# A change to a kernel

A Trainium2 kernel in raw Bass. Each change is traced through the code before it is run; then its result is given, and at the end why.

## The inputs

From the reference program:

~~~python
D_MODEL = 1024
BATCH = 1
SEQ = 512
DEPTH = 1
DEC_BATCH = 8
DEC_SEQ = 8
PAST_LEN = 4096
PAGE_SIZE = 128
CONV_CH = D_MODEL // 2
CONV_WIDTH = 31
N_HEADS = 8
HEAD_DIM = (D_MODEL // 2) // N_HEADS
ATT_W = N_HEADS * HEAD_DIM
N_IDX_HEADS = 8
IDX_DIM = 64
IDX_TOPK_MAX = 256
Q_BLOCK = 128
N_GROUPS = 4
EXPERTS_PER_GROUP = 8
N_EXPERTS = N_GROUPS * EXPERTS_PER_GROUP
TOP_K_IN_GROUP = 2
D_EXPERT = D_MODEL // 4
PLE_DIM = 256
LN_EPS = 1e-5
DEEPNORM_ALPHA = (2.0 * DEPTH) ** 0.25
DEEPNORM_BETA = (8.0 * DEPTH) ** -0.25
IDX_SCALE = (N_IDX_HEADS * IDX_DIM) ** -0.5
IN_SIZES = (CONV_CH, CONV_CH, ATT_W, ATT_W, ATT_W, N_IDX_HEADS * IDX_DIM, IDX_DIM, N_IDX_HEADS, D_MODEL, D_MODEL)
IN_COLS = sum(IN_SIZES)
IN_SPLITS = tuple(int(c) for c in np.cumsum(IN_SIZES)[:-1])
kernel_name = 'hybrid_conv_dsa_hmoe_deepnorm_step'
~~~

The reference program's inputs, by name, type and shape:

~~~text
x_prompt: float32 [1, 512, 1024]
x_sample: float32 [8, 8, 1024]
cache_k: float32 [1, 320, 128, 8, 64]
cache_v: float32 [1, 320, 128, 8, 64]
cache_kidx: float32 [1, 320, 128, 64]
state_conv: float32 [1, 8, 30, 512]
page_table: int32 [8, 32]
p_prompt: float32 [1, 1, 512, 256]
p_sample: float32 [1, 8, 8, 256]
ln0_g: float32 [1024]
ln0_b: float32 [1024]
w_in: float32 [1, 1024, 5192]
b_gate: float32 [1, 2048]
conv_w: float32 [1, 31, 512]
conv_b: float32 [1, 512]
lnc_g: float32 [1, 512]
lnc_b: float32 [1, 512]
w_conv_out: float32 [1, 512, 1024]
w_attn_out: float32 [1, 512, 1024]
w_o: float32 [1, 1024, 1024]
ln1_g: float32 [1, 1024]
ln1_b: float32 [1, 1024]
w_rg: float32 [1, 1024, 4]
b_rg: float32 [1, 4]
w_re: float32 [1, 1024, 32]
b_re: float32 [1, 32]
w_eg: float32 [1, 32, 1024, 256]
w_eu: float32 [1, 32, 1024, 256]
w_ed: float32 [1, 32, 256, 1024]
w_pg: float32 [1, 1024, 1024]
w_pp: float32 [1, 256, 1024]
ln2_g: float32 [1, 1024]
ln2_b: float32 [1, 1024]
~~~

## The kernel

This version passes the check below. Parts that the changes do not touch are left out, as marked.

~~~python
from contextlib import ExitStack
import numpy as np
import concourse.bass as bass
from concourse import mybir
F32 = mybir.dt.float32
I32 = mybir.dt.int32
U32 = mybir.dt.uint32
ALU = mybir.AluOpType
ACT = mybir.ActivationFunctionType
AX = mybir.AxisListType
P = 128
D = 1024
KC = D // P
NP = 512
NB, NQ = 8, 8
NS = NB * NQ
N = NP + NS
PT = NP // P
TILES = [(t * P, P) for t in range(PT)] + [(NP, NS)]
NT = len(TILES)
H, HD = 8, 64
CC = H * HD // P
CW = 31
PRE = CW - 1
PAGES, PG, NPOOL = 32, 128, 320
# ... lines 26 to 38 left out
ISC = float((H * HD) ** -0.5)
# ... lines 40 to 44 left out
C_A, C_B, C_Q, C_K, C_V, C_QI, C_KI, C_GC, C_GA = 0, 512, 1024, 1536, 2048, 2560, 3072, 3144, 4168
GW = 256
WSLOTS = 3
RING = 4
KXS = 4
KXP = 8
BLK = 64
NOVER = (2 * N - NE) // (BLK + 1)
NBLK = NE + NOVER
# ... lines 54 to 69 left out
    kind, n = BLOCKS[p]
    return n if kind == "base" else NE + n
def constants():
    i = np.arange(P)
    par, h, q = i // 64, (i // 8) % 8, i % 8
    rb, rq = (i // 8) % 8, i % 8
    c = {}
    c["ident"] = np.eye(P)
# ... lines 78 to 85 stand in the diff
    c["qrow"] = np.repeat(i[:, None] == n[None, :], H, 1)
    c["qcol"] = (np.arange(2 * NS - GQ)[None, :] == (NS - GQ + i // 32)[:, None]) & (i[:, None] % 32 < H)
    c["own"] = (i[:, None] % 32) == np.arange(H)[None, :]
    c["bsel"] = ((i // 8)[:, None] == np.arange(8)[None, :])
    c["iota"] = np.broadcast_to(np.arange(64), (P, 64))
# ... lines 91 to 96 left out
    at, col, parts = 0, {}, []
    for k, v in c.items():
        col[k] = (at, v.shape[1])
        at += v.shape[1]
        parts.append(v.astype(np.float32))
    return np.ascontiguousarray(np.concatenate(parts, 1)), col
CONST, CCOL = constants()
UNITS = PT * H
# ... lines 105 to 118 stand in the diff
                jobs += [(kind + "P", g, c), (kind + "S", g, c)]
    jobs += [("ktok", t) for t in range(NT)]
    for g in range(2):
        jobs += [("v", g, t) for t in range(NT)]
    jobs += [("state", s) for s in range(2)]
    for kind in "ba":
# ... lines 125 to 144 left out
    for kind in ("cb", "ab"):
# ... lines 146 to 158 left out
JOBS = schedule()
NUM = {j: n for n, j in enumerate(JOBS)}
def after(*job):
    return NUM[job] + 1
# ... lines 163 to 166 left out
        TNUM[_j] = len(TNUM)
TJOBS = list(TNUM)
TR = 4
TAKEN_AT = {}
# ... lines 171 to 178 stand in the diff
           + [(C_B + g * GW, GW, ("bP", g, 0), ("bS", g, 1)) for g in range(2)]
           + [(C_A + g * GW, GW, ("aP", g, 0), ("aS", g, 1)) for g in range(2)]
           + [(C_GC + g * GW, GW, ("gcP", g, 0), ("gcS", g, 1)) for g in range(4)]
           + [(C_GA + g * GW, GW, ("gaP", g, 0), ("gaS", g, 1)) for g in range(4)]
           + [(g * GW, GW, ("cbP", g, 0), ("cbS", g, 1), "w_conv_out") for g in range(4)]
           + [(g * GW, GW, ("abP", g, 0), ("abS", g, 1), "w_attn_out") for g in range(4)]
           + [(g * GW, GW, ("wo", g, 0), ("wo", g, NT - 1), "w_o") for g in range(4)])
# ... lines 186 to 191 stand in the diff
def program(nc, I, O, S):
    ctx = ExitStack()
    with ctx:
        KB = 256
        arena = ctx.enter_context(nc.sbuf_tensor("arena", [P, 207 * KB + 128], F32))
        top = [0]
        def view(at, shape):
            n = int(np.prod(shape))
            ap = arena[:, at:at + n]
            if len(shape) == 2:
                ap = ap.rearrange("p (a b) -> p a b", b=shape[1])
            elif len(shape) == 3:
                ap = ap.rearrange("p (a b c) -> p a b c", b=shape[1], c=shape[2])
            elif len(shape) == 4:
                ap = ap.rearrange("p (a b c d) -> p a b c d", b=shape[1], c=shape[2], d=shape[3])
            return ap
        def take(*shape):
            at = top[0]
            top[0] += (int(np.prod(shape)) + 7) // 8 * 8
            assert top[0] <= 207 * KB + 128, (shape, top[0] / KB)
            return view(at, shape)
        def sem(name):
            return ctx.enter_context(nc.semaphore(name))
        cst = take(CONST.shape[1])
        C = {k: cst[:, a:a + n] for k, (a, n) in CCOL.items()}
        ident = C["ident"]
# ... lines 218 to 223 left out
        ht_at = top[0]
        hT = take(KC, N)
        wring = take(WSLOTS, KC, GW)
        x_at = top[0]
        mixT = take(KC, N)
# ... lines 229 to 237 stand in the diff
        vtok = take(NT, H * HD)
        qiT = take(CC, NP)
        kiP = take(NP)
        xt = view(q_at, (2, D))
        ht = view(q_at + 2 * D, (2, D))
        lng = view(q_at + 4 * D, (D,))
        lnb = view(q_at + 5 * D, (D,))
        kt_at = top[0]
        ktok = take(2, H * HD)
        qiS = take(NB, H, NQ)
        kiS = take(NS)
        kw = take(NT, 72)
# ... lines 250 to 257 stand in the diff
        wcol = take(NB)
        cvec = take(CC, 34)
        bgate = take(16)
        vals = take(TOPS)
# ... lines 262 to 268 left out
        offs = take(2, NS).bitcast(I32)
        bias = take(KEYS)
        knew = take(CC, NS)
        psm = take(KEYS)
# ... lines 273 to 279 stand in the diff
        osum = tbuf[:, 2]
        newsel = view(work_at, (NQ, TOPS))
# ... lines 282 to 287 stand in the diff
        def kv(g, u):
            return kv_odd[u // 4][:, u % 4, :] if g % 2 else kv_even[:, u, :]
        qz = view(q_at + 2 * CC * N, (NS, CC, H))
        assert NS * CC * H <= PT * H * HD
# ... lines 292 to 308 left out
        rb = region(q_at + 2 * D, b_end)
# ... lines 310 to 357 left out
        PS = [ctx.enter_context(nc.psum_tensor(f"ps{i}", [P, 512], F32)) for i in range(8)]
        const_in = sem("const_in")
        vec_in = sem("vec_in")
        x_in = [sem("x_in0"), sem("x_in1")]
        norm_step = sem("norm_step")
        h_ready = sem("h_ready")
        var_ready = sem("var_ready")
        root_ready = sem("root_ready")
        h_out = [sem("h_out0"), sem("h_out1")]
        w_in_ = [sem(f"w_in{i}") for i in range(WSLOTS)]
        full = sem("full")
        drained = sem("drained")
        pages_in = sem("pages_in")
        kx_in = [sem(f"kx_in{i}") for i in range(KXS)]
        kxi_ready = sem("kxi_ready")
        z_ready = sem("z_ready")
        w2_ready = sem("w2_ready")
        summed = sem("summed")
# ... lines 376 to 378 left out
        glu_ready = sem("glu_ready")
# ... lines 380 to 445 left out
        yt_in = [sem(f"yt_in{i}") for i in range(3)]
        y_ready = sem("y_ready")
        out_done = sem("out_done")
        passed = {e: sem(f"{e}_passed") for e in ("pool", "pe", "act", "dve", "sp")}
# ... lines 450 to 463 stand in the diff
                at, cols = WGROUPS[n][:2]
                if len(WGROUPS[n]) == 4:
                    src = I["w_in"].rearrange("(p k) c -> p k c", k=KC)
                elif WGROUPS[n][4] == "w_pg":
                    src = I["w_pg"].rearrange("(p k) c -> p k c", k=KC)
                else:
                    src = I[WGROUPS[n][4]].rearrange("(k p) c -> p k c", p=P)
                sp.dma_start(wring[:, n % WSLOTS, 0:src.shape[1], 0:cols], src[:, :, at:at + cols]).then_inc(w_in_[n % WSLOTS], 16)
            def load_expert(e):
# ... lines 473 to 494 stand in the diff
                    sp.wait_ge(taken, TAKEN_AT[("abS", 3, 1)])
                    for m in range(n, n + WSLOTS):
                        load_w(m)
                    sp.dma_start(lng1, I["ln1_g"].rearrange("(a d) -> a d", a=1).to_broadcast([P, D])).then_inc(ln_in, 16)
                    sp.dma_start(lnb1, I["ln1_b"].rearrange("(a d) -> a d", a=1).to_broadcast([P, D])).then_inc(ln_in, 16)
                    sp.dma_start(wr, I["w_r"].rearrange("(p k) c -> p k c", k=KC)).then_inc(wr_in, 16)
                    sp.dma_start(br, I["b_r"].rearrange("(a d) -> a d", a=1).to_broadcast([P, NG + NE])).then_inc(wr_in, 16)
                    sp.dma_start(pairid, I["pairid"]).then_inc(wr_in, 16)
                    sp.dma_start(ptok, I["p_prompt"].rearrange("(t p) c -> p t c", p=P)).then_inc(p_in, 16)
                    sp.dma_start(ptoks[0:NS], I["p_sample"]).then_inc(p_in, 16)
                    for e in range(3):
                        load_expert(e)
                    for t, (at, rows) in enumerate(TILES):
                        sp.wait_ge(x1_ready, t + 1)
                        sp.dma_start(S["x1"][at:at + rows, :], hres[0:rows, t, :]).then_inc(x1_out, 16)
                    sp.dma_start(lng1, I["ln2_g"].rearrange("(a d) -> a d", a=1).to_broadcast([P, D])).then_inc(ln2_in, 16)
                    sp.dma_start(lnb1, I["ln2_b"].rearrange("(a d) -> a d", a=1).to_broadcast([P, D])).then_inc(ln2_in, 16)
# ... lines 512 to 516 left out
            def load_y(t):
                at, rows = TILES[t]
                sp.dma_start(ytok[0:rows, t % 3].rearrange("p j d -> p (j d)"),
                             S["ypair"].rearrange("(n j) d -> n (j d)", j=2)[at:at + rows, :]).then_inc(yt_in[t % 3], 16)
# ... lines 521 to 525 left out
            for t in range(NT):
                at, rows = TILES[t]
                sp.wait_ge(y_ready, t + 1)
                sp.dma_start(O["y_p"][at:at + rows, :] if t < PT else O["y_s"], hres[0:rows, t, :]).then_inc(out_done, 16)
# ... lines 530 to 532 left out
            sp.wait_ge(stdone, 16)
            sp.wait_ge(nc_out, 16 * (NB + 1))
            for t in range(2):
                sp.wait_ge(h_out[t], 16 * (3 - t))
            sp.wait_ge(kt_out[0], 48)
# ... lines 538 to 544 stand in the diff
            pl.wait_ge(vpad_ready, 2)
            pl.dma_start(pgi, I["pt_cols"]).then_inc(pages_in, 16)
            pl.wait_ge(pages_in, 16)
            for j in range(KXP):
                nc.gpsimd.tensor_scalar(kxi[:, :, j], pgi, KXP, j, ALU.mult, ALU.add).then_inc(kxi_ready, 1)
            pl.wait_ge(kxi_ready, KXP)
            src = I["cache_kidx"].rearrange("a (j r) d -> (a j) (r d)", j=KXP)
            for i in range(2):
                for j in range(KXP):
                    m = i * KXP + j
# ... lines 555 to 563 stand in the diff
                    pl.wait_ge(pv_done, g - 1)
                for j in range(GQ):
                    for t in range(2):
                        n = g * GQ + j
                        pl.indirect_dma_start(kv(g, 2 * j + t), None, I["kv"],
# ... lines 569 to 571 left out
            pl.wait_ge(full, after("pv", UNITS - 1))
            pl.wait_ge(st_out, 16 * 2 * NT)
            nc.gpsimd.memset(qz, 0.0).then_inc(qz_clear, 1)
            pl.wait_ge(drained, after("cbS", 3, 1))
            for g in range(1, NGR):
                gather_keys(g)
            pl.wait_ge(wr_in, 48)
            nc.gpsimd.memset(fill, 2 * N).then_inc(fill_set, 1)
            pl.wait_ge(fill_set, 1)
            pl.dma_start(S["pairs"].rearrange("(s i) o -> s (i o)", s=BLK), fill[0:BLK]).then_inc(filled, 16)
            pl.wait_ge(filled, 16)
            pl.wait_ge(slots_ready, 2)
# ... lines 584 to 587 left out
            pl.wait_ge(full, after("pT", NT - 1))
            nc.gpsimd.memset(xg, 0.0).then_inc(xg_clear, 1)
            pl.wait_ge(xg_clear, 1)
            pl.wait_ge(scattered, 32 * NT)
            pl.wait_ge(table_ready, 1)
            for h in range(2):
                pl.dma_start(prow[0:NBLK, h, :], S["pairs"].rearrange("(i s) o -> i (s o)", s=BLK)).then_inc(list_in, 16)
            def load_over(i):
                if i:
                    pl.wait_ge(y_full, POS[("over", i - 1)] + 1)
                else:
                    pl.wait_ge(full, after("pp", 3, NT - 1))
# ... lines 600 to 604 left out
            def gather(p):
                if p >= XR:
                    pl.wait_ge(xt_full, p - XR + 1)
                i = block_id(p)
                pl.indirect_dma_start(xg[:, p % XR, :], None, S["x1"].rearrange("n (h d) -> (n h) d", h=2),
                                      bass.IndirectOffsetOnAxis(ap=glist[:, i:i + 1], axis=0),
                                      bounds_check=2 * N - 1, oob_is_err=False).then_inc(xg_in[p % XR], 16)
            def scatter(p):
                i = block_id(p)
                pl.wait_ge(y_act, p + 1)
                pl.indirect_dma_start(S["ypair"].rearrange("n (h d) -> (n h) d", h=2),
                                      bass.IndirectOffsetOnAxis(ap=slist[:, i:i + 1], axis=0), ys[:, p % YR, :], None,
                                      bounds_check=4 * N - 1, oob_is_err=False).then_inc(y_out[p % YR], 16)
            pl.wait_ge(glist_ready, 1)
            pl.wait_ge(x1_out, 16 * NT)
# ... lines 620 to 629 left out
        @block.tensor
        def _(pe):
            def bank(job):
                n = NUM[job]
                if n >= RING:
# ... lines 635 to 642 stand in the diff
                return wring[:, group.slot, :, c0:c1]
            def feature_rows(out, w, a, b):
                for k in range(KC):
                    mm = nc.tensor.matmul(out, w[:, k], hT[:, k, a:b], start=(k == 0), stop=(k == KC - 1))
                return mm
            def token_rows(out, w, t):
                at, rows = TILES[t]
# ... lines 650 to 661 stand in the diff
                pe.wait_ge(qz_ready, 1)
                pe.wait_ge(vpad_ready, 2)
                def turn_keys(g):
                    for j in range(GQ):
# ... lines 666 to 693 left out
                def turn_weights(g):
# ... lines 695 to 699 left out
                    nc.tensor.transpose(PS[7][0:NS, 2 * P:3 * P], psm[:, 2 * P:KEYS], ident).then_inc(bpt_full, 1)
# ... lines 701 to 722 left out
            for job in JOBS:
                kind, a = job[0], job[1:]
                if job == ("abP", 0, 0):
                    sample_attention()
                group(job)
                ps = bank(job)
                if kind == "vec":
# ... lines 730 to 742 stand in the diff
                    mm = feature_rows(ps[:, :], weights(a[1] * P, a[1] * P + P), 0, NP)
                elif kind in ("gcS", "gaS"):
                    mm = feature_rows(ps[:, 0:NS], weights(a[1] * P, a[1] * P + P), NP, N)
                elif kind == "ncS":
                    pe.wait_ge(glu_ready, 1 + 3 * CC)
# ... lines 748 to 772 left out
                elif kind == "pv":
                    t, h = divmod(a[0], H)
                    o = 64 * (h % 2)
                    pe.wait_ge(drained, after("pt", a[0]))
# ... lines 777 to 790 left out
                elif kind in ("cbP", "cbS", "abP", "abS"):
                    src = convo if kind[0] == "c" else oT
# ... lines 793 to 806 left out
                elif kind == "pT":
                    rows = TILES[a[0]][1]
                    pe.wait_ge(p_in, 32)
                    src = ptok[:, a[0]] if a[0] < PT else ptoks[0:NS]
                    for j in range(PLE // P):
                        mm = nc.tensor.transpose(ps[:, j * P:j * P + rows], src[0:rows, j * P:(j + 1) * P], ident[0:rows, 0:rows])
                elif kind == "rt":
                    pe.wait_ge(wr_in, 48)
                    pe.wait_ge(drained, after("x1T", a[0], 1))
# ... lines 816 to 831 left out
                elif kind == "x1T":
                    t, s = a
                    rows = TILES[t][1]
                    pe.wait_ge(x1_ready, t + 1)
                    src = hres[0:rows, t, :].rearrange("r (p k) -> r k p", k=KC)
# ... lines 837 to 851 stand in the diff
                elif kind == "kiS":
                    for d in range(2):
                        mm = feature_rows(ps[64 * d:64 * d + 64, 0:NS], weights(0, 64), NP, N)
                elif kind == "kw":
# ... lines 856 to 859 left out
                elif kind == "kxT":
                    i, p, s = a
                    m = i * KXP + p
                    if s == 0:
# ... lines 864 to 885 stand in the diff
                        for d in range(2):
                            mm = nc.tensor.matmul(ps[64 * d:64 * d + 64, nb * 4:nb * 4 + 4], qiS[64 * d:64 * d + 64, nb].rearrange("p h q -> p (h q)"),
# ... lines 888 to 895 stand in the diff
                        pe.wait_ge(drained, after("kS", 1, 1))
                    for c in range(CC):
                        mm = nc.tensor.transpose(ps[0:rows, c * P:(c + 1) * P], kT[:, c, at:at + rows], ident)
                elif kind == "v":
                    mm = token_rows(ps[0:TILES[a[1]][1], 0:GW], weights(0, GW), a[1])
                elif kind == "state":
                    pe.wait_ge(vec_in, 64)
# ... lines 903 to 906 left out
                mm.then_inc(full, 1)
# ... lines 908 to 934 left out
            def hid_turn(p):
# ... lines 936 to 938 left out
                nc.tensor.transpose(PS[4][:, 0:P], hid[:, p % 2, :], ident).then_inc(ht_full, 1)
# ... lines 940 to 956 left out
            pe.wait_ge(drained, len(JOBS))
            nc.tensor.transpose(PS[4][:, 0:NBLK], prowf[0:NBLK], ident[0:NBLK, 0:NBLK]).then_inc(plist_full, 1)
# ... lines 959 to 966 left out
                    turn(p + 1)
                if p:
                    down(p - 1)
            hid_turn(NBLK - 1)
# ... lines 971 to 978 stand in the diff
                nc.scalar.activation(mv[0:rows, 3:4], mv[0:rows, 2:3], ACT.Sqrt).then_inc(root_ready, 1)
            def hand_over(job, width, rows=P, func=cp, scale=1.0):
                i = TNUM[job]
                if i >= TR:
                    old = TJOBS[i - TR]
                    if old[0] == "qk":
                        act.wait_ge(full, after("pt", old[1]))
# ... lines 986 to 993 left out
            def sample_attention():
                act.wait_ge(nc_out, 16 * (NB + 1))
                for g in range(NGR):
# ... lines 997 to 1000 left out
                    for j in range(GQ):
                        m = 4 * g + j
                        act.wait_ge(k_turned, 2 * m + 1)
                        nc.scalar.activation(kts[:, j, :, 0:P], PS[2 + 2 * m % 4].rearrange("p (c k) -> p c k", c=CC), cp).then_inc(k_act, 1)
# ... lines 1005 to 1012 left out
                    nc.scalar.activation(ptm.rearrange("p t r -> p (t r)"), PS[7][:, 0:3 * P], cp).then_inc(bpt_ready, 1)
            roots = NT
            for job in JOBS:
                kind, a = job[0], job[1:]
                n = NUM[job]
                ps = PS[n % RING]
# ... lines 1019 to 1025 stand in the diff
                    root(2 * NT + a[0], TILES[a[0]][1])
                act.wait_ge(full, n + 1)
                if kind == "vec":
                    nc.scalar.activation(bgate, ps[:, 136:152], cp)
                    ins = nc.scalar.activation(cvec, ps[:, 0:136].rearrange("p (c r) -> p c r", c=CC), cp)
                elif kind == "hT":
                    t, s = a
                    at, rows = TILES[t]
                    ins = nc.scalar.activation(hT[:, 4 * s:4 * s + 4, at:at + rows],
                                               ps.rearrange("p (j r) -> p j r", j=4)[:, :, 0:rows], cp)
                elif kind == "qiP":
                    if a == (0, 0):
                        act.wait_ge(h_out[0], 48)
# ... lines 1039 to 1045 stand in the diff
                    ins = nc.scalar.activation(kiS, ps[:, 0:NS], cp)
                elif kind == "kw":
                    at, rows = TILES[a[0]]
                    ins = nc.scalar.activation(kw[0:rows, a[0], :], ps[0:rows, 0:72], cp)
                elif kind == "wcol":
                    ins = nc.scalar.activation(wcol, ps[:, 0:NB], cp)
# ... lines 1052 to 1064 stand in the diff
                    ins = nc.scalar.activation(scn, ps[:, 0:4], cp, scale=ISC)
                elif kind in ("kP", "qP", "bP", "aP"):
                    c = 2 * a[0] + a[1]
                    if kind == "aP":
                        ins = nc.scalar.activation(gluP[:, c, PRE:], ps[:, :], cp)
# ... lines 1070 to 1117 left out
                elif kind == "cv":
                    rows = TILES[a[0]][1]
                    if a[0] >= 2:
                        act.wait_ge(full, after("cn", a[0] - 2))
# ... lines 1122 to 1154 left out
                ins.then_inc(drained, 1)
# ... lines 1156 to 1164 left out
                if kind == "ncP":
                    act.wait_ge(drained, n + 1)
                    act.dma_start(O["conv_p"], ktok[0:PRE, 1, :]).then_inc(nc_out, 16)
                    for b in range(NB):
                        act.dma_start(O["conv_s"][b, PRE - NQ:PRE, :], ktok[b * NQ:(b + 1) * NQ, 0, :]).then_inc(nc_out, 16)
                if kind == "kw":
                    act.wait_ge(drained, n + 1)
                    dst = O["kidx_p"][at:at + rows, :] if a[0] < PT else O["kidx_s"]
                    act.dma_start(dst, kw[0:rows, a[0], 0:64]).then_inc(st_out, 16)
                if kind == "ktok":
                    at = TILES[t][0]
                    act.wait_ge(drained, n + 1)
                    dst = O["k_p"][at:at + rows, :] if t < PT else O["k_s"]
                    act.dma_start(dst, ktok[0:rows, t % 2, :]).then_inc(kt_out[t % 2], 16)
                    if t == NT - 1:
                        for s in range(2):
                            act.wait_ge(kt_out[s], 16 * (3 - s))
                        for s in range(2):
                            act.dma_start(ktok[0:120, s, :], I["state"][120 * s:120 * s + 120, :]).then_inc(vec_in, 16)
                if kind == "v" and a[0] == 1:
                    at, rows = TILES[a[1]]
                    act.wait_ge(drained, n + 1)
                    dst = O["v_p"][at:at + rows, :] if a[1] < PT else O["v_s"]
                    act.dma_start(dst, vtok[0:rows, a[1], :]).then_inc(st_out, 16)
            def sigmoid_act(p):
# ... lines 1190 to 1192 left out
                nc.scalar.activation(sig, PS[2 + p % 2][:, 0:P], ACT.Sigmoid).then_inc(s_done, 1)
            def rows_act(p):
# ... lines 1195 to 1197 left out
                nc.scalar.activation(ys[:, p % YR, :], PS[5 + p % 2][:, :], cp).then_inc(y_act, 1)
# ... lines 1199 to 1207 left out
        def _(dve):
            steps = [0]
            def step(ins):
                steps[0] += 1
# ... lines 1212 to 1224 stand in the diff
                nc.vector.tensor_scalar(mv[0:rows, 2:3], mv[0:rows, 1:2], EPS, None, ALU.add).then_inc(var_ready, 1)
                dve.wait_ge(root_ready, t + 1)
                step(nc.vector.reciprocal(mv[0:rows, 2:3], mv[0:rows, 3:4]))
# ... lines 1228 to 1247 stand in the diff
                nc.vector.max_index(idxu[:, r * 8:r * 8 + 8], m, work)
                step(nc.vector.match_replace(work, m, work, TAKEN))
            L = [lst[:, i, :] for i in range(8)]
            V = nc.vector
# ... lines 1252 to 1256 left out
            V.tensor_scalar(key, idxu, 2.0, C["par"], ALU.mult, ALU.add)
            V.tensor_scalar(L[6], L[5].bitcast(U32), 2.0, C["par"], ALU.mult, ALU.add)
# ... lines 1259 to 1263 left out
            v0, k0, reven = vals[0:NS], key[0:NS], row[0:NS]
# ... lines 1265 to 1289 left out
            def slot(job, width, rows=P):
                dve.wait_ge(drained, NUM[job] + 1)
                return tbuf[0:rows, TNUM[job] % TR, 0:width]
            for c in range(CC):
                dve.wait_ge(drained, after("aS", 1, 1))
                V.tensor_tensor(gluP[:, c, PRE:], gluP[:, c, PRE:], convo[:, c, 0:NP], ALU.mult).then_inc(glu_ready, 1)
                V.tensor_tensor(gs[:, c, :].rearrange("p (b q) -> p b q", b=NB), gluS[:, c, :, PRE:],
                                convo[:, c, NP:N].rearrange("p (b q) -> p b q", b=NB), ALU.mult).then_inc(glu_ready, 1)
                dve.wait_ge(glu_ready, 1 + 3 * c + 2)
                V.tensor_copy(gluS[:, c, :, PRE:], gs[:, c, :].rearrange("p (b q) -> p b q", b=NB)).then_inc(glu_ready, 1)
# ... lines 1300 to 1323 left out
            dve.wait_ge(bias_ready, PT - 1)
# ... lines 1325 to 1340 left out
            for c in range(CC):
                for out, src in ((convo[:, c, 0:NP], lambda w: gluP[:, c, w:w + NP]),
# ... lines 1343 to 1346 left out
                    V.scalar_tensor_tensor(out, src(CW - 1), cvec[:, c, CW - 1:CW], out, ALU.mult, ALU.add).then_inc(conv_ready, 1)
# ... lines 1348 to 1355 left out
            for t in range(NT):
                rows = TILES[t][1]
                dve.wait_ge(drained, after("cv", t))
# ... lines 1359 to 1361 left out
            for t in range(NT):
                at, rows = TILES[t]
                dve.wait_ge(drained, after("cn", t))
                V.tensor_tensor(convo[:, :, at:at + rows], convo[:, :, at:at + rows], csig[:, :, at:at + rows], ALU.mult).then_inc(csilu_ready, 1)
# ... lines 1366 to 1370 left out
            dve.wait_ge(drained, after("cbS", 3, 1))
            V.memset(PS[0][:, :], 0.0).then_inc(ps_clear, 1)
            V.memset(PS[6][:, :], 0.0).then_inc(ps_clear, 1)
            V.memset(PS[7][:, :], 0.0).then_inc(ps_clear, 1)
            V.tensor_copy(kts[:, :, :, TOPS:], knew.unsqueeze(1).to_broadcast([P, GQ, CC, NS])).then_inc(ps_clear, 1)
            for g in range(NGR):
                if g:
                    dve.wait_ge(lg_full, g)
                for j in range(GQ):
                    m = 4 * g + j
                    dve.wait_ge(k_turned, 2 * m + 2)
                    V.tensor_copy(kts[:, j, :, P:2 * P], PS[2 + (2 * m + 1) % 4].rearrange("p (c k) -> p c k", c=CC)).then_inc(k_dve, 1)
# ... lines 1383 to 1390 left out
                V.scalar_tensor_tensor(om[:, g % 2].rearrange("p (h d) -> p h d", h=H), PS[0].rearrange("p (h d) -> p h d", h=H),
                                       sm[:, 11:12], C["own"].unsqueeze(2).to_broadcast([P, H, HD]), ALU.mult, ALU.mult).then_inc(om_ready, 1)
            dve.wait_ge(ot_full, NGR)
            V.tensor_copy(osum[0:NS], PS[1][0:NS, :]).then_inc(os_ready, 1)
            dve.wait_ge(os_full, 1)
            V.tensor_copy(oT[:, :, NP:N], PS[7][:, 0:CC * NS].rearrange("p (c n) -> p c n", c=CC)).then_inc(o_taken, 1)
# ... lines 1397 to 1405 left out
            for g in range(4):
                for t in range(NT):
                    rows = TILES[t][1]
                    r = hres[0:rows, t, g * GW:(g + 1) * GW]
                    V.scalar_tensor_tensor(r, r, ALPHA, slot(("wo", g, t), GW, rows), ALU.mult, ALU.add).then_inc(taken, 1)
# ... lines 1411 to 1423 left out
            dve.wait_ge(drained, after("rt", NT - 1))
# ... lines 1425 to 1473 left out
            def ple_gate(g):
                for t in range(NT):
                    rows = TILES[t][1]
                    V.tensor_copy(pgk[0:rows, t, :], slot(("pg", g, t), GW, rows)).then_inc(taken, 1)
            def ple_add(g):
                if g == 0:
                    dve.wait_ge(x1_out, 16 * NT)
                    dve.wait_ge(full, after("x1T", NT - 1, 1))
# ... lines 1482 to 1489 left out
            def blocks_and_slots():
                dve.wait_ge(drained, after("rank"))
                cnt = ranks[:, NT * NE:]
                nb, incl, base, t1 = [blocks[:, i, :] for i in range(4)]
# ... lines 1494 to 1506 left out
                V.tensor_scalar(widx, again, float(P), C["part"], ALU.mult, ALU.add).then_inc(table_ready, 1)
# ... lines 1508 to 1528 left out
            V.tensor_scalar(slist, plist, 2.0, C["par"], ALU.mult, ALU.add)
            V.tensor_scalar(glist, prows, 2.0, C["par"], ALU.mult, ALU.add).then_inc(glist_ready, 1)
            def xt_dve(p):
# ... lines 1532 to 1534 left out
                V.tensor_copy(xT[:, p % 3].rearrange("p j r -> p (j r)"), PS[p % 2][:, :]).then_inc(xt_drained, 1)
            def hid_dve(p):
                dve.wait_ge(s_done, p + 1)
                V.tensor_tensor(act_, sig, PS[2 + p % 2][:, 0:P], ALU.mult).then_inc(a_done, 1)
# ... lines 1539 to 1541 left out
                V.tensor_tensor(hid[:, p % 2, :], act_, PS[2 + p % 2][:, P:2 * P], ALU.mult).then_inc(hid_ready, 1)
                dve.wait_ge(hid_ready, p + 1)
            def ht_dve(p):
# ... lines 1545 to 1547 left out
                V.tensor_copy(hidT[:, p % 2, :], PS[4][:, 0:P]).then_inc(ht_drained, 1)
# ... lines 1549 to 1567 left out
def kernel(**inputs):
# ... lines 1569 to 1573 left out
    arrays = {
# ... lines 1575 to 1578 left out
        "pt_rows": np.tile(np.repeat(pt, NQ, 0), (2, 1)), "pt_cols": pt.reshape(2, P).T,
# ... lines 1580 to 1594 left out
    I = {k: nc.dram_tensor("in_" + k, v.shape, mybir.dt.from_np(v.dtype), kind="ExternalInput").ap() for k, v in arrays.items()}
# ... lines 1596 to 1599 left out
    S = {"x1": nc.dram_tensor("scr_x1", [N, D], F32, kind="Internal").ap(),
         "ypair": nc.dram_tensor("scr_ypair", [2 * N, D], F32, kind="Internal").ap(),
         "pairs": nc.dram_tensor("scr_pairs", [NBLK * BLK, 1], I32, kind="Internal").ap(),
         "h": nc.dram_tensor("scr_h", [N, D], F32, kind="Internal").ap()}
# ... lines 1604 to 1611 left out
~~~

## The check

Each version is built for the chip and then run in the instruction-level simulator with its race detector on. The run must end, and the outputs must be finite and agree with the reference within bounds. A version can fail by a data race, a semaphore race, a deadlock, NaN or inf, wrong values, a read of memory that it has not written, or a refusal by the build. The simulator fills memory that was never written with NaN and refuses most reads of bytes that still belong to an earlier tile. The race detector takes semaphore waits and drains, with what follows from them, as order. Queue order serves between TensorE's matmuls and transposes, except in the row-tile case below; on another engine it does not order a compute instruction's write after an earlier compute instruction's read, whatever the distance. It also counts as data races, when nothing orders them, two engines on one PSUM bank and 32-partition quadrant, reads included; two matmuls from different row tiles of one tiling mode into one bank and quadrant; and two Pool instructions in which different Q7 cores both read or both write the same 16 partitions, the cores being counted from each operand's start partition. A wait on an engine's compute instruction covers its earlier compute instructions. Most reads of SBUF or PSUM bytes last written under another tensor's name are refused, padding included.

## Change 1, to the kernel above

~~~diff
--- before.py
+++ after.py
@@ -78,8 +78,8 @@
     c["before"] = (i[:, None] < i[None, :])
     c["ones"] = np.ones((P, P))
     c["causal"] = np.where(i[None, :] <= i[:, None], 0.0, NEG)
-    c["w2mask"] = np.stack([(par[:, None] == par[None, :]) & (rb[None, :] == b) & (q[:, None] == rq[None, :])
-                            for b in range(NB)], 1).reshape(P, -1)
+    bq = np.arange(32)
+    c["w2mask"] = np.stack([(bq[None, :] // 8 == b % 4) & (q[:, None] == bq[None, :] % 8) for b in range(NB)], 1).reshape(P, -1)
     c["newmask"] = np.where(2 * np.arange(4)[None, :] + par[:, None] <= rq[:, None], 0.0, NEG)
     c["qsel"] = ((i % 8)[:, None] == q[None, :])
     n = np.arange(NS)
@@ -105,14 +105,18 @@
 def schedule():
     jobs = []
     jobs += [("vec",)]
-    jobs += [("hT", t, s) for t in range(NT) for s in range(2)]
+    jobs += [("hT", PT, s) for s in range(2)]
+    jobs += [("qiS", 0), ("qiS", 1), ("kiS",), ("kw", PT), ("wcol",)]
+    for p in range(KXP):
+        jobs += [("kxT", 0, p, s) for s in range(2)]
+        if p % 2:
+            jobs += [("hT", p // 2, s) for s in range(2)]
+    jobs += [("scn",), ("scnew",)]
+    jobs += [("kxT", 1, p, s) for p in range(KXP) for s in range(2)]
+    jobs += [("sc", i, c, b) for c in range(4) for b in range(4) for i in range(2)]
     for g in range(2):
-        jobs += [("qiP", g, c) for c in range(2)] + [("qiS", g)]
-    jobs += [("kiP",), ("kiS",)] + [("kw", t) for t in range(NT)] + [("wcol",)]
-    for i in range(2):
-        jobs += [("kxT", i, p, s) for p in range(KXP) for s in range(2)]
-        jobs += [("sc", i, c, b) for c in range(4) for b in range(4)]
-    jobs += [("scn",), ("scnew",)]
+        jobs += [("qiP", g, c) for c in range(2)]
+    jobs += [("kiP",)] + [("kw", t) for t in range(PT)]
     for kind in "kq":
         for g in range(2):
             for c in range(2):
@@ -171,8 +175,9 @@
 for _j in TJOBS:
     if _j[0] != "qk":
         TAKEN_AT[_j] = len(TAKEN_AT) + 1
-WGROUPS = ([(C_QI + g * GW, GW, ("qiP", g, 0), ("qiS", g)) for g in range(2)]
-           + [(C_KI, 72, ("kiP",), ("kw", NT - 1))]
+LN_ORDER = [PT] + list(range(PT))
+WGROUPS = ([(C_QI + g * GW, GW, ("qiS", g), ("qiP", g, 1)) for g in range(2)]
+           + [(C_KI, 72, ("kiS",), ("kw", PT - 1))]
            + [(C_K + g * GW, GW, ("kP", g, 0), ("kS", g, 1)) for g in range(2)]
            + [(C_Q + g * GW, GW, ("qP", g, 0), ("qS", g, 1)) for g in range(2)]
            + [(C_V + g * GW, GW, ("v", g, 0), ("v", g, NT - 1)) for g in range(2)]
@@ -186,6 +191,7 @@
 for _g in range(4):
     WGROUPS += [(_g * GW, GW, ("pg", _g, 0), ("pg", _g, NT - 1), "w_pg"), (_g * GW, GW, ("pp", _g, 0), ("pp", _g, NT - 1), "w_pp")]
 GROUP_AT = {g[2]: n for n, g in enumerate(WGROUPS)}
+INDEXER_GROUP = {"qiS": 0, "qiP": 0, "kiS": 2, "kiP": 2, "kw": 2}
 def hold(eng, passed, signal, value):
     eng.wait_ge(signal, value)
     eng.sem_inc(passed, 1)
@@ -229,9 +235,9 @@
         gluP = take(CC, PRE + NP)
         gluS = take(CC, NB, PRE + NQ)
         convo = take(CC, N)
-        kx = view(x_at, (KXS, P * HD // KXP))
         ki_at = top[0]
-        kiT = take(4, PAGES, PG // 2)
+        kiT = [take(4, PAGES, PG // 2), view(ki_at - 4 * PAGES * PG // 2, (4, PAGES, PG // 2))]
+        assert ki_at - 4 * PAGES * PG // 2 >= x_at + 2 * P * HD // KXP
         q_at = top[0]
         qT = take(CC, N)
         kT = take(CC, N)
@@ -250,8 +256,8 @@
         work_at = top[0]
         work = take(WORK)
         rel_at = top[0]
-        rel = take(2, 512)
-        w2 = take(NB, P)
+        rel = take(2, 2, 512)
+        w2 = take(NB, 32)
         rln = take(NB * 4)
         scn = take(4)
         zsel = take(P)
@@ -273,7 +279,9 @@
         ptm = take(3, P)
         score = take(NP)
         b_end = top[0] = top[0] + 320
+        tbuf_at = top[0]
         tbuf = take(TR, 512)
+        kx = [view(at + i * P * HD // KXP, (P * HD // KXP,)) for at in (x_at, tbuf_at) for i in range(2)]
         kts = view(work_at, (GQ, CC, KEYS))
         assert work_at + GQ * CC * KEYS <= offs_at
         om = tbuf[:, 0:2]
@@ -282,6 +290,7 @@
         pbias = view(work_at, (PT, NP))
         lst = view(rel_at, (8, TOPS))
         ptile = view(rel_at, (2, PT, P))
+        vec_rows = ktok
         kv_even = view(ki_at, (8, 2 * H * HD))
         kv_odd = (view(ht_at, (4, 2 * H * HD)), view(x_at + KC * N, (4, 2 * H * HD)))
         assert 4 * 2 * H * HD <= KC * N and x_at + KC * N + 4 * 2 * H * HD <= ki_at
@@ -450,14 +459,16 @@
         block = ctx.enter_context(nc.Block())
         @block.sync
         def _(sp):
+            sp.dma_start(xt[0:NS, 0, :], I["x_sample"]).then_inc(x_in[0], 16)
             sp.dma_start(cst, I["const"]).then_inc(const_in, 16)
             sp.dma_start(lng, I["ln0_g"].rearrange("(a d) -> a d", a=1).to_broadcast([P, D])).then_inc(const_in, 16)
             sp.dma_start(lnb, I["ln0_b"].rearrange("(a d) -> a d", a=1).to_broadcast([P, D])).then_inc(const_in, 16)
             sp.dma_start(pti, I["pt_rows"]).then_inc(const_in, 16)
-            def load_x(t):
+            def load_x(i):
+                t = LN_ORDER[i]
                 at, rows = TILES[t]
                 src = I["x_prompt"][at:at + rows, :] if t < PT else I["x_sample"]
-                sp.dma_start(xt[0:rows, t % 2, :], src).then_inc(x_in[t % 2], 16)
+                sp.dma_start(xt[0:rows, i % 2, :], src).then_inc(x_in[i % 2], 16)
             def load_w(n):
                 if n >= WSLOTS:
                     sp.wait_ge(full, after(*WGROUPS[n - WSLOTS][3]))
@@ -473,22 +484,23 @@
                 s = e % 3
                 sp.dma_start(eset[s][:, 0:2 * KC * F], I["w_gu"][e * P:(e + 1) * P, :]).then_inc(up_in[s], 16)
                 sp.dma_start(eset[s][:, 2 * KC * F:], I["w_dn"][e * P:(e + 1) * P, :]).then_inc(down_in[s], 16)
-            load_x(0)
+            load_w(0)
+            load_w(1)
             load_x(1)
-            for n in range(WSLOTS):
-                load_w(n)
-            for t in range(NT):
+            load_w(2)
+            for i, t in enumerate(LN_ORDER):
                 at, rows = TILES[t]
-                sp.wait_ge(h_ready, t + 1)
-                sp.dma_start(S["h"][at:at + rows, :], ht[0:rows, t % 2, :]).then_inc(h_out[t % 2], 16)
-                if t + 2 < NT:
-                    load_x(t + 2)
+                sp.wait_ge(h_ready, i + 1)
+                sp.dma_start(S["h"][at:at + rows, :], ht[0:rows, i % 2, :]).then_inc(h_out[i % 2], 16)
+                if i + 2 < NT:
+                    load_x(i + 2)
             sp.dma_start(O["conv_s"][:, 0:PRE - NQ, :], I["state"].rearrange("(b r) c -> b r c", b=NB)[:, NQ:, :]).then_inc(stdone, 16)
             for n in range(WSLOTS, len(WGROUPS)):
                 if WGROUPS[n][2] == ("abP", 0, 0):
                     sp.wait_ge(pv_done, NGR - 1)
+                    for i in range(2):
+                        sp.wait_ge(h_out[i], 16 * (3 - i))
                     for t, (at, rows) in enumerate(TILES):
-                        sp.wait_ge(h_out[t % 2], 16 * (3 - t % 2))
                         sp.dma_start(hres[0:rows, t, :], S["h"][at:at + rows, :]).then_inc(hres_in, 16)
                 if WGROUPS[n][2] == ("pg", 0, 0):
                     sp.wait_ge(full, after("wo", 3, NT - 1))
@@ -538,7 +550,6 @@
             sp.wait_ge(kt_out[1], 32)
         @block.gpsimd
         def _(pl):
-            nc.gpsimd.memset(gluP[:, :, 0:PRE], 0.0).then_inc(glu_ready, 1)
             nc.gpsimd.memset(bias, 0.0).then_inc(vpad_ready, 1)
             pl.wait_ge(vpad_ready, 1)
             nc.gpsimd.memset(vtok[NS:P, PT, :], 0.0).then_inc(vpad_ready, 1)
@@ -555,9 +566,11 @@
                     if m >= KXS:
                         o = m - KXS
                         pl.wait_ge(full, after("kxT", o // KXP, o % KXP, 1))
-                    pl.indirect_dma_start(kx[:, m % KXS, :], None, src,
+                    pl.indirect_dma_start(kx[m % KXS], None, src,
                                           bass.IndirectOffsetOnAxis(ap=kxi[:, i, j:j + 1], axis=0)
                                           ).then_inc(kx_in[m % KXS], 16)
+            pl.wait_ge(full, after("sc", 1, 3, 3))
+            nc.gpsimd.memset(gluP[:, :, 0:PRE], 0.0).then_inc(glu_ready, 1)
             pl.wait_ge(drained, after("offs"))
             def gather_keys(g):
                 if g >= 2:
@@ -635,8 +648,10 @@
                     pe.wait_ge(drained, n - RING + 1)
                 return PS[n % RING]
             def group(job):
-                if job in GROUP_AT:
-                    n = GROUP_AT[job]
+                if job in GROUP_AT or job[0] in INDEXER_GROUP:
+                    n = GROUP_AT[job] if job in GROUP_AT else INDEXER_GROUP[job[0]]
+                    if job[0] in ("qiP", "qiS"):
+                        n = job[1]
                     pe.wait_ge(w_in_[n % WSLOTS], 16 * (n // WSLOTS + 1))
                     group.slot = n % WSLOTS
             def weights(c0, c1):
@@ -650,12 +665,16 @@
                 for k in range(KC):
                     mm = nc.tensor.matmul(out, hT[:, k, at:at + rows], w[:, k], start=(k == 0), stop=(k == KC - 1))
                 return mm
-            sums = []
-            def head_sum(i, c, b):
-                pe.wait_ge(drained, after("sc", i, c, b))
-                nb = 4 * i + b
-                nc.tensor.matmul(PS[4 + c][:, :], w2[:, nb, :], rel[:, NUM[("sc", i, c, b)] % 2, :],
-                                 start=(nb == 0), stop=(nb == NB - 1)).then_inc(summed, 1)
+            pairs = []
+            def head_sums(c, b):
+                pe.wait_ge(drained, after("sc", 1, c, b))
+                for i in range(2):
+                    nb = 4 * i + b
+                    for e in range(2):
+                        r = 64 * (e ^ i) + 32 * i
+                        mm = nc.tensor.matmul(PS[4 + c][r:r + 32, :], w2[64 * e:64 * e + 64, nb, :],
+                                              rel[64 * e:64 * e + 64, (4 * c + b) % 2, i, :], start=(b == 0), stop=(b == 3))
+                mm.then_inc(summed, 1)
             def sample_attention():
                 pe.wait_ge(drained, after("cbS", 3, 1))
                 pe.wait_ge(ps_clear, 4)
@@ -730,13 +749,14 @@
                     pe.wait_ge(const_in, 64)
                     pe.wait_ge(vec_in, 32)
                     for c in range(CC):
-                        mm = nc.tensor.transpose(ps[:, c * 34:c * 34 + 34], convo[0:34, 0, c * P:(c + 1) * P], ident[0:34, 0:34])
-                    mm = nc.tensor.transpose(ps[:, 136:152], convo[0:16, 1, 0:P], ident[0:16, 0:16])
+                        mm = nc.tensor.transpose(ps[:, c * 34:c * 34 + 34], vec_rows[0:34, 0, c * P:(c + 1) * P], ident[0:34, 0:34])
+                    mm = nc.tensor.transpose(ps[:, 136:152], vec_rows[0:16, 1, 0:P], ident[0:16, 0:16])
                 elif kind == "hT":
                     t, s = a
                     rows = TILES[t][1]
-                    pe.wait_ge(h_ready, t + 1)
-                    src = ht[0:rows, t % 2, :].rearrange("r (p k) -> r k p", k=KC)
+                    i = LN_ORDER.index(t)
+                    pe.wait_ge(h_ready, i + 1)
+                    src = ht[0:rows, i % 2, :].rearrange("r (p k) -> r k p", k=KC)
                     for j in range(4):
                         mm = nc.tensor.transpose(ps[:, j * P:j * P + rows], src[:, 4 * s + j, :], ident[0:rows, 0:rows])
                 elif kind in ("gcP", "gaP"):
@@ -837,15 +857,13 @@
                     for j in range(4):
                         mm = nc.tensor.transpose(ps[:, j * P:j * P + rows], src[:, 4 * s + j, :], ident[0:rows, 0:rows])
                 elif kind in ("qiP", "kP", "qP", "bP", "aP"):
-                    if kind == "qiP" and a == (0, 0):
-                        pe.wait_ge(drained, after("hT", NT - 1, 1))
                     mm = feature_rows(ps[:, :], weights(a[1] * P, a[1] * P + P), 0, NP)
                 elif kind in ("kS", "qS", "bS", "aS"):
                     mm = feature_rows(ps[:, 0:NS], weights(a[1] * P, a[1] * P + P), NP, N)
                 elif kind == "qiS":
-                    for j in range(4):
-                        for d in range(2):
-                            mm = feature_rows(ps[64 * d:64 * d + 64, j * NS:(j + 1) * NS], weights(j * 64, j * 64 + 64), NP, N)
+                    pe.wait_ge(drained, after("hT", PT, 1))
+                    for j in range(2):
+                        mm = feature_rows(ps[:, j * NS:(j + 1) * NS], weights(j * P, j * P + P), NP, N)
                 elif kind == "kiP":
                     for d in range(2):
                         mm = feature_rows(ps[64 * d:64 * d + 64, :], weights(0, 64), 0, NP)
@@ -864,22 +882,27 @@
                         pe.wait_ge(kx_in[m % KXS], 16 * (m // KXS + 1))
                     for j in range(4):
                         o = (4 * s + j) * P
-                        mm = nc.tensor.transpose(ps[:, j * P:j * P + P], kx[:, m % KXS, o:o + P], ident)
+                        mm = nc.tensor.transpose(ps[:, j * P:j * P + P], kx[m % KXS][:, o:o + P], ident)
                 elif kind == "sc":
                     i, c, b = a
-                    nb = 4 * i + b
-                    if (c, b) == (0, 0):
-                        pe.wait_ge(drained, after("kxT", i, KXP - 1, 1))
+                    if job == ("sc", 0, 0, 0):
+                        pe.wait_ge(drained, after("kxT", 1, KXP - 1, 1))
                         pe.wait_ge(w2_ready, NB)
-                    for d in range(2):
-                        mm = nc.tensor.matmul(ps[64 * d:64 * d + 64, :], qiS[64 * d:64 * d + 64, nb].rearrange("p h q -> p (h q)"),
-                                              kiT[64 * d:64 * d + 64, b, 8 * c:8 * c + 8, :], start=True, stop=True)
-                    mm.then_inc(full, 1)
-                    sums.append(a)
-                    if len(sums) > 1:
-                        head_sum(*sums.pop(0))
-                    if (c, b) == (3, 3):
-                        head_sum(*sums.pop(0))
+                    if i == 0:
+                        pairs.append(ps)
+                        continue
+                    for i in range(2):
+                        ps = (pairs[-1], PS[NUM[job] % RING])[i]
+                        for d in range(2):
+                            o = 64 * (d ^ i)
+                            mm = nc.tensor.matmul(ps[o:o + 64, :], qiS[64 * d:64 * d + 64, 4 * i + b].rearrange("p h q -> p (h q)"),
+                                                  kiT[i][64 * d:64 * d + 64, b, 8 * c:8 * c + 8, :], start=True, stop=True)
+                        mm.then_inc(full, 1)
+                    n = 4 * c + b
+                    if n:
+                        head_sums((n - 1) // 4, (n - 1) % 4)
+                    if n == 15:
+                        head_sums(c, b)
                     continue
                 elif kind == "scn":
                     for nb in range(NB):
@@ -888,8 +911,12 @@
                                                   kiS[64 * d:64 * d + 64, nb * NQ + d:nb * NQ + NQ:2], start=True, stop=True)
                 elif kind == "scnew":
                     pe.wait_ge(drained, after("scn"))
+                    pe.wait_ge(w2_ready, NB)
                     for nb in range(NB):
-                        mm = nc.tensor.matmul(ps[:, 0:4], w2[:, nb, :], rln[:, nb * 4:nb * 4 + 4], start=(nb == 0), stop=(nb == NB - 1))
+                        for d in range(2):
+                            r = 64 * d + 32 * (nb // 4)
+                            mm = nc.tensor.matmul(ps[r:r + 32, 0:4], w2[64 * d:64 * d + 64, nb, :], rln[64 * d:64 * d + 64, nb * 4:nb * 4 + 4],
+                                                  start=(nb % 4 == 0), stop=(nb % 4 == 3))
                 elif kind == "ktok":
                     at, rows = TILES[a[0]]
                     if a[0] == 0:
@@ -971,8 +998,8 @@
             down(NBLK - 1)
         @block.scalar
         def _(act):
-            act.dma_start(convo[0:34, 0, 0:512], I["cvec"]).then_inc(vec_in, 16)
-            act.dma_start(convo[0:16, 1, 0:P], I["b_gate"].rearrange("(r c) -> r c", c=P)).then_inc(vec_in, 16)
+            act.dma_start(vec_rows[0:34, 0, :], I["cvec"]).then_inc(vec_in, 16)
+            act.dma_start(vec_rows[0:16, 1, 0:P], I["b_gate"].rearrange("(r c) -> r c", c=P)).then_inc(vec_in, 16)
             cp = ACT.Copy
             def root(n, rows):
                 act.wait_ge(var_ready, n + 1)
@@ -1019,7 +1046,7 @@
                 if job == ("abP", 0, 0):
                     sample_attention()
                 if kind == "hT" and a[1] == 0:
-                    root(a[0], TILES[a[0]][1])
+                    root(LN_ORDER.index(a[0]), TILES[a[0]][1])
                 if kind == "cn":
                     root(NT + a[0], TILES[a[0]][1])
                 if kind == "x1T" and a[1] == 0:
@@ -1039,7 +1066,10 @@
                         act.wait_ge(h_out[1], 32)
                     ins = nc.scalar.activation(qiT[:, 2 * a[0] + a[1], :], ps[:, :], cp)
                 elif kind == "qiS":
-                    ins = nc.scalar.activation(qiS[:, :, 4 * a[0]:4 * a[0] + 4, :], ps[:, 0:256].rearrange("p (j b q) -> p b j q", j=4, b=NB), cp)
+                    for d in range(2):
+                        for e in range(2):
+                            ins = nc.scalar.activation(qiS[64 * d:64 * d + 64, :, 4 * a[0] + e:4 * a[0] + 4:2, :],
+                                                       ps[64 * e:64 * e + 64, 0:2 * NS].rearrange("p (j b q) -> p b j q", j=2, b=NB), cp)
                 elif kind == "kiP":
                     ins = nc.scalar.activation(kiP, ps[:, :], cp)
                 elif kind == "kiS":
@@ -1052,13 +1082,13 @@
                 elif kind == "kxT":
                     i, p, s = a
                     k0 = p * 8 + 4 * s
-                    ins = nc.scalar.activation(kiT.rearrange("p b g k -> p (b g) k")[:, :, k0:k0 + 4],
+                    ins = nc.scalar.activation(kiT[i].rearrange("p b g k -> p (b g) k")[:, :, k0:k0 + 4],
                                                ps.rearrange("p (j g) -> p g j", j=4), cp)
                 elif kind == "sc":
-                    if NUM[job] >= NUM[("sc", 0, 0, 0)] + 2:
-                        i, c, b = a
-                        act.wait_ge(summed, 16 * i + 4 * c + b - 1)
-                    ins = nc.scalar.activation(rel[:, n % 2, :], ps[:, :], ACT.Relu)
+                    i, c, b = a
+                    if 4 * c + b >= 2:
+                        act.wait_ge(summed, 4 * c + b - 1)
+                    ins = nc.scalar.activation(rel[:, (4 * c + b) % 2, i, :], ps[:, :], ACT.Relu)
                 elif kind == "scn":
                     ins = nc.scalar.activation(rln, ps[:, 0:NB * 4], ACT.Relu)
                 elif kind == "scnew":
@@ -1212,13 +1242,13 @@
                 ins.then_inc(norm_step, 1)
                 dve.wait_ge(norm_step, steps[0])
             dve.wait_ge(const_in, 64)
-            for t in range(NT):
-                rows = TILES[t][1]
+            for t, tile in enumerate(LN_ORDER):
+                rows = TILES[tile][1]
                 x, h = xt[0:rows, t % 2, :], ht[0:rows, t % 2, :]
                 dve.wait_ge(x_in[t % 2], 16 * (t // 2 + 1))
                 if t >= 2:
                     dve.wait_ge(h_out[t % 2], 16 * (t // 2))
-                    dve.wait_ge(full, after("hT", t - 2, 1))
+                    dve.wait_ge(full, after("hT", LN_ORDER[t - 2], 1))
                 nc.vector.bn_stats(st[0:rows, 0, :], x[:, 0:512])
                 step(nc.vector.bn_stats(st[0:rows, 1, :], x[:, 512:1024]))
                 step(nc.vector.bn_aggr(mv[0:rows, 0:2], st[0:rows]))
@@ -1228,20 +1258,20 @@
                 step(nc.vector.tensor_scalar(h, x, mv[0:rows, 0:1], mv[0:rows, 2:3], ALU.subtract, ALU.mult))
                 step(nc.vector.tensor_tensor(h, h, lng[0:rows], ALU.mult))
                 nc.vector.tensor_tensor(h, h, lnb[0:rows], ALU.add).then_inc(h_ready, 1)
-            dve.wait_ge(drained, after("kw", NT - 1))
+            dve.wait_ge(drained, after("kw", PT))
             nc.vector.tensor_tensor(zsel[0:NS, :].rearrange("p (a h q) -> p a h q", a=2, h=H),
                                     C["qsel"][0:NS, :].rearrange("p (a h q) -> p a h q", a=2, h=H),
                                     kw[0:NS, NT - 1, 64:72].unsqueeze(1).unsqueeze(3).to_broadcast([NS, 2, H, NQ]),
                                     ALU.mult).then_inc(z_ready, 1)
             dve.wait_ge(drained, after("wcol"))
             for b in range(NB):
-                nc.vector.tensor_scalar(w2[:, b, :], C["w2mask"][:, b * P:(b + 1) * P], wcol[:, b:b + 1], None,
+                nc.vector.tensor_scalar(w2[:, b, :], C["w2mask"][:, b * 32:(b + 1) * 32], wcol[:, b:b + 1], None,
                                         ALU.mult).then_inc(w2_ready, 1)
-            for c in range(4):
-                dve.wait_ge(summed, 16 + 4 * c + 4)
-                step(nc.vector.tensor_scalar(work[:, c * 512:(c + 1) * 512], PS[4 + c][:, :], ISC, None, ALU.mult))
             dve.wait_ge(drained, after("scnew"))
             step(nc.vector.tensor_tensor(work[:, HALF:], scn, C["newmask"], ALU.add))
+            for c in range(4):
+                dve.wait_ge(summed, 4 * c + 4)
+                step(nc.vector.tensor_scalar(work[:, c * 512:(c + 1) * 512], PS[4 + c][:, :], ISC, None, ALU.mult))
             for r in range(TOPS // 8):
                 m = vals[:, r * 8:r * 8 + 8]
                 step(nc.vector.max(m, work))
~~~

### Trace

1. The hunks, in the diff's order.
- `w2mask` goes from [P, 8·128] to [P, 8·32].
- `schedule()`: tile PT is normalised and indexed first. The page-key transposes for i=0 interleave with `hT` of tiles 0..3, the `sc` jobs pair over i, and prompt indexing moves to the end.
- `LN_ORDER` = [4,0,1,2,3]; the first `WGROUPS` entries and `INDEXER_GROUP` change.
- `kx` moves partly to `tbuf`, and `kiT` becomes two views. `rel` becomes (2,2,512), `w2` (NB,32), and `vec_rows` is `ktok`.
- SP: x_sample loads first, weights earlier, and h stores follow `LN_ORDER`.
- Pool: the `gluP` memset moves behind `sc`.
- PE: `group`, `head_sums`, `hT`, `qiS`, `sc` and `scnew` are rewritten.
- ACT: the vector loads, `root` index, and `qiS`, `kxT`, `sc` drains.
- DVE: LN order, the wait before `zsel`, `w2` slices, and `scnew` before the four score evacuations.

2. Are the new mask and score layout consistent? For nb=4i+b, `w2mask` column bq keeps bq//8 == b and q == bq%8. In `sc`, `o = 64 * (d ^ i)`, so half e of the bank holds d = e^i. `r = 64 * (e ^ i) + 32 * i` then gives 64d+32i, and column 8b+q lands in row 64d+8·nb+q, which is the old row order. Values agree.

3. Row tiles in `head_sums`: do two write one quadrant of `PS[4 + c]`? (e,i) = (0,0) gives r=0, (1,0) gives 64, (0,1) gives 96, (1,1) gives 32. Each quadrant has one row tile, and its accumulation starts at b==0 and stops at b==3. The Trainium skill's PSUM page says that `first_mm` clears a bank only on the quadrants written, so the four groups do not disturb each other. In `sc`, i=0 sends row tile 0 to partitions 0..63 and row tile 64 to 64..127; i=1 swaps them. Disjoint. `scnew` uses `r = 64 * d + 32 * (nb // 4)`, again one row tile per quadrant.

4. `full` counting under `continue`: the i=0 job adds nothing, and the i=1 trip issues both banks' matmuls with one `mm.then_inc(full, 1)` each. ACT waits n+1 for the i=0 job, met by the first increment. `rel` slot (4c+b)%2 is reused at n=4c+b≥2 after `summed` reaches n-1, which `head_sums` of number n-2 provides. PE on trip n issues the matmuls first and then `head_sums` of n-1, whose wait needs the drain of pair n-1 only. No cycle there.

5. Memory: `kx` pieces hold 128·64/8 = 1024 words each; two at `x_at` and two in `tbuf`, whose 4·512 words exactly fit. `kiT[1]` takes 8192 words below `ki_at`, and the assert keeps it above the first two pieces. The `gluP` memset now waits for `after("sc", 1, 3, 3)`, after the last read of `kiT`. `vec` no longer uses `convo`. `rel` grows 4 KiB per partition while `w2` and the constants shrink by 3 KiB each, so space falls.

6. Now the new start order. Job numbers: vec 0; hT(4,0), hT(4,1) 1, 2; qiS 3, 4; kiS 5; kw(4) 6; wcol 7; kxT(0,0,·) 8, 9; kxT(0,1,·) 10, 11; hT(0,0), hT(0,1) 12, 13. PE and ACT both walk `for job in JOBS` in this order. Question: can DVE supply everything that jobs up to 7 need before job 12 runs?

7. DVE runs `for t, tile in enumerate(LN_ORDER)` for all five trips, and only after the loop comes `dve.wait_ge(drained, after("kw", PT))` and the write of `zsel` with `.then_inc(z_ready, 1)`. `zsel` is the operand of `wcol`. The body of `wcol` on PE is among the lines left out. Its dependency can still be bounded: DVE's `w2` code waits for `drained` of `wcol`, so `wcol` cannot be ordered by anything later than `z_ready`, and the passing version needs PE's read of `zsel` ordered after its write. So PE waits for `z_ready` at `wcol` or before it.

8. First trip, t=0 (tile 4): DVE waits `x_in[0]` ≥ 16, gives `var_ready` 1, and waits `root_ready` ≥ 1. ACT drains vec, and at job 1 calls `root(LN_ORDER.index(4), ...)` = root(0). It waits `var_ready` ≥ 1 and gives `root_ready` 1. `h_ready` becomes 1 and PE turns hT(4,·). Fine.

9. Trip t=1 (tile 0): DVE does its statistics, gives `var_ready` 2, then `dve.wait_ge(root_ready, t + 1)` = 2. The second root is issued by ACT where `kind == "hT" and a[1] == 0` for tile 0, which is job 12, root(1). Before it ACT must pass `act.wait_ge(full, n + 1)` for job 7, `full` ≥ 8. The 8th increment is that of `wcol`. The three printed `root` calls for this loop are at `hT`, `cn` and `x1T`; only the `hT` one gives index 1.

10. PE finishes jobs 0..6: `qiS` waits only `drained` after hT(4,1), `group` waits for weights, and kiS and kw(4) need only weights and hT columns of tile 4. ACT drains them, so `drained` reaches 7. At job 7 PE stops on `z_ready`, which is 0, since DVE is inside trip t=1. The cycle closes: DVE needs `root_ready` 2, ACT's root(1) needs `full` 8, `wcol` needs `z_ready` 1, and `z_ready` needs DVE to leave its loop. Even without the root, trip t=3 would stop on `dve.wait_ge(full, after("hT", LN_ORDER[2 - 1], 1))`, job 13, behind `wcol` too.

11. Could the old order have hidden the same wait? There all `hT` jobs preceded `kw` and `wcol`, so every root came before job wcol. The interleaving is what moved hT(0..3) behind it; the `zsel` code was not moved into the LN loop.

12. Could something fail earlier than the stall? The work done before it includes the x and weight loads, the vec transposes from `vec_rows` (waited by `vec_in` 32), one LN tile, and the page gathers into fresh `kx` slots. Those slots lie apart from `ht` and `xt`, and the fifth gather waits for kxT, never reached. Nothing there shows a race.

13. Weighing: the stall holds on every schedule, because it rests on program order within PE, ACT and DVE. The score arithmetic and bank layout look sound but are not reached. The one unseen point is the `wcol` wait, which the operand forces. The forecast is a deadlock, with ACT and PE held at `wcol` and DVE held in its second LN trip.

Verdict before the run: it deadlocks (chance of passing: 3 in 100).

### Result

The version deadlocked.

~~~text
DeadlockException: Deadlock detected!
simulate(): machine quiescent with 25 timeline(s) still parked — deadlock:
  core 0 I-1418: parked on SemWait { wait: SyncWait { sync_type: semaphore, id: 121, ant_name: Some("z_ready"), wait_mode: sem_ge_imm, wait_value: Some(1), wait_reg: None }, receive_overhead_ns: 29 }
  core 0 I-331: parked on SemWait { wait: SyncWait { sync_type: semaphore, id: 113, ant_name: Some("full"), wait_mode: sem_ge_imm, wait_value: Some(10), wait_reg: None }, receive_overhead_ns: 8 }
  core 0 I-65: parked on SemWait { wait: SyncWait { sync_type: semaphore, id: 105, ant_name: Some("h_ready"), wait_mode: sem_ge_imm, wait_value: Some(2), wait_reg: None }, receive_overhead_ns: 0 }
  core 0 I-7079: parked on SemWait { wait: SyncWait { sync_type: semaphore, id: 113, ant_name: Some("full"), wait_mode: sem_ge_imm, wait_value: Some(8), wait_reg: None }, receive_overhead_ns: 8 }
[cut]
~~~

## Trying a fix

Step 10 found this cycle. PE is parked on `z_ready` 1; ACT waits for `full` 8, `wcol`; SP's `h_ready` 2 and Pool's `full` 10 follow. The list is cut. Writing `zsel` after normalisation trip 0 breaks the cycle and keeps the new order.

~~~diff
--- before.py
+++ after.py
@@ -1259,9 +1259,10 @@
                 step(nc.vector.tensor_tensor(h, h, lng[0:rows], ALU.mult))
                 nc.vector.tensor_tensor(h, h, lnb[0:rows], ALU.add).then_inc(h_ready, 1)
-            dve.wait_ge(drained, after("kw", PT))
-            nc.vector.tensor_tensor(zsel[0:NS, :].rearrange("p (a h q) -> p a h q", a=2, h=H),
-                                    C["qsel"][0:NS, :].rearrange("p (a h q) -> p a h q", a=2, h=H),
-                                    kw[0:NS, NT - 1, 64:72].unsqueeze(1).unsqueeze(3).to_broadcast([NS, 2, H, NQ]),
-                                    ALU.mult).then_inc(z_ready, 1)
+                if t == 0:
+                    dve.wait_ge(drained, after("kw", PT))
+                    nc.vector.tensor_tensor(zsel[0:NS, :].rearrange("p (a h q) -> p a h q", a=2, h=H),
+                                            C["qsel"][0:NS, :].rearrange("p (a h q) -> p a h q", a=2, h=H),
+                                            kw[0:NS, NT - 1, 64:72].unsqueeze(1).unsqueeze(3).to_broadcast([NS, 2, H, NQ]),
+                                            ALU.mult).then_inc(z_ready, 1)
             dve.wait_ge(drained, after("wcol"))
             for b in range(NB):
~~~

After trip 0, `kw(4)` needs only tile 4 and loaded weights, so `drained` reaches 7, `z_ready` rises and `wcol` runs before `root(1)`. `w2` may stay behind the loop, since `scnew` follows the last `hT` job. No semaphore total or allocation changes. The main risk is a second fault in the score or buffer code that the stall hid; recounting the banks, `summed` and the views shows none. Chance of passing: 82 in 100.

The patched version passed the check.

The run confirms that the wait cycle is gone and that the score layout and `head_sums`, which the stall had kept from running, pass the check, as do the moved buffers; the patched version was not run on a chip. The patch cures the fault and adds no semaphore. It gives up an overlap: DVE cannot begin trip 1 until `kw(4)` is drained. Moving every prompt `hT` job up ahead of `wcol` would also break this cycle (not run), but would lose the change's interleaving.

## Why change 1 failed

The rule comes from the code: each engine runs its own instructions in order, so a signal raised after a loop depends on every trip of that loop. In the first kernel every `hT` job preceded `wcol`, so all the entry roots came before it and the same place for `zsel` was safe. A chip would hang too: the Trainium skill's page "Debugging Trainium Hangs" lists unsatisfiable semaphore waits as a cause (not run).

The trace in hindsight. Steps 9 and 10 decided it and hold. Step 12's remark that "the fifth gather waits for kxT" fits the parked wait on `full` for job 9.

Step 7 rested on the left-out body of `wcol` and said so; I-1418 bears out its wait. That DVE stood in its second trip follows although its line is cut: SP had passed `h_ready` 1 and was parked on 2. That it waited there for `root_ready` 2 is inferred from the printed code.

Step 10's further stop, on `hT` job 13, is real in the failing order. The patched version passes it because `zsel` is written before that trip. It also keeps the score layout of steps 2 to 4, which step 13 judged sound though unreached.

To carry over. When jobs are reordered in a schedule that several engines walk, follow each semaphore raised after a loop on one engine, and check that no job needing it now holds up the jobs that feed that loop's later trips.
